# A change to a kernel

A Trainium2 kernel in raw Bass. Each change is traced through the code before it is run; then its result is given, and at the end why.

## The inputs

From the reference program:

~~~python
D_MODEL = 1024
BATCH = 1
SEQ = 256
DEPTH = 2
DEC_BATCH = 8
DEC_SEQ = 1
PAST_LEN = 2048
PAGE_SIZE = 128
D_MIX = 2 * D_MODEL
ML_WIDTH = 3 * D_MIX // 8
ML_HEADS = 6
ML_DH = ML_WIDTH // ML_HEADS
SSD_WIDTH = 3 * D_MIX // 8
SSD_HEADDIM = 64
SSD_HEADS = SSD_WIDTH // SSD_HEADDIM
SSD_STATE = 128
SSD_GROUPS = 2
SSD_CONV_DIM = SSD_WIDTH + 2 * SSD_GROUPS * SSD_STATE
CONV_W = 4
RET_WIDTH = D_MIX // 4
RET_HEADS = 4
RET_DH = RET_WIDTH // RET_HEADS
ROPE_BASE = 10000.0
CHUNK = 128
MEM_LEN = 256
CA_HEADS = 4
CA_DH = D_MODEL // CA_HEADS
D_FF = 11 * D_MODEL // 4
N_EXPERTS = 8
TOP_K = 2
D_EXPERT = D_FF // 2
N_DENSE = (DEPTH + 1) // 2
N_MOE = DEPTH // 2
D_IN_PROJ = 4 * ML_WIDTH + 2 * ML_HEADS + SSD_WIDTH + SSD_CONV_DIM + SSD_HEADS + 4 * RET_WIDTH
EPS = 1e-6
kernel_name = 'hybrid_mlstm_ssd_retention_decoder_step'
~~~

The reference program's inputs, by name, type and shape:

~~~text
x_prompt: float32 [1, 256, 1024]
x_sample: float32 [8, 1, 1024]
state_mlstm_c: float32 [2, 8, 6, 128, 128]
state_mlstm_n: float32 [2, 8, 6, 128]
state_mlstm_m: float32 [2, 8, 6]
state_ssd_conv: float32 [2, 8, 3, 1280]
state_ssd: float32 [2, 8, 12, 64, 128]
state_ret: float32 [2, 8, 4, 128, 128]
cache_mem_k: float32 [2, 8, 256, 4, 256]
cache_mem_v: float32 [2, 8, 256, 4, 256]
mem_prompt: float32 [1, 256, 1024]
norm_mix: float32 [2, 1024]
w_in: float32 [2, 1024, 7192]
ml_i_bias: float32 [2, 6]
ml_f_bias: float32 [2, 6]
ml_norm: float32 [2, 768]
ssd_conv_w: float32 [2, 4, 1280]
ssd_conv_b: float32 [2, 1280]
ssd_dt_bias: float32 [2, 12]
ssd_a_log: float32 [2, 12]
ssd_d: float32 [2, 12]
ssd_norm: float32 [2, 768]
ret_norm: float32 [2, 512]
w_out: float32 [2, 2048, 1024]
norm_ca: float32 [2, 1024]
norm_mem: float32 [2, 1024]
w_ca_q: float32 [2, 1024, 1024]
w_ca_k: float32 [2, 1024, 1024]
w_ca_v: float32 [2, 1024, 1024]
w_ca_o: float32 [2, 1024, 1024]
norm_ffn: float32 [2, 1024]
ffn_w_gate: float32 [1, 1024, 2816]
ffn_w_up: float32 [1, 1024, 2816]
ffn_w_down: float32 [1, 2816, 1024]
moe_w_router: float32 [1, 1024, 8]
moe_w_gate: float32 [1, 8, 1024, 1408]
moe_w_up: float32 [1, 8, 1024, 1408]
moe_w_down: float32 [1, 8, 1408, 1024]
norm_final: float32 [1024]
~~~

## The kernel

This version passes the check below. Parts that the changes do not touch are left out, as marked.

~~~python
from contextlib import ExitStack
import numpy as np
import concourse.bass as bass
from concourse import mybir
F32 = mybir.dt.float32
F32R = mybir.dt.float32r
ALU = mybir.AluOpType
ACT = mybir.ActivationFunctionType
AX = mybir.AxisListType
P = 128
D_MODEL, SEQ, DEPTH, NB = 1024, 256, 2, 8
PAST_LEN = 2048
KT = D_MODEL // P
NT = SEQ + NB
NH, SH, RH = 6, 12, 4
SP = SH // 2
NE, TOP_K = 8, 2
MEM, CAH = 256, 4
F_TILES = 11
CONV_T = 10
SQ_TILES = 2
EPS = 1e-6
MASKED = -30000.0
# ... lines 24 to 32 stand in the diff
BLOCK = 2048
PIECE, BUFS, AHEAD = BLOCK // 2, 4, 3
IN_BLOCKS, IN_ITERS, PEEL = 28, 7, 2
GU_BLOCKS, DOWN_BLOCKS = F_TILES, KT
PAIR_BLOCKS, PAIR_EMPTY = 2 * (GU_BLOCKS + DOWN_BLOCKS), 2
PAIR_PIECES = 2 * PAIR_BLOCKS
DOWN_REST = (F_TILES - KT) * P
G_MIX, G_CA, G_MEM, G_FFN, G_ML, G_SSD, G_RET, CONV_B, CONV_K, D_SKIP = 0, 8, 16, 24, 32, 38, 44, 48, 58, 98
N_PAR = 104
C_ID, C_MASK, C_ONES, C_EPS, N_FIRST = 0, 128, 256, 384, 386
# ... lines 43 to 57 left out
class Ring:
    def __init__(self):
        self.used, self.at, self.piece, self.i, self.half = [0] * SLOTS, 0, 0, None, 0
    def block(self):
        if self.at in EMPTY_PLACES:
            self.at += PAIR_EMPTY
        s = self.at % SLOTS
        self.at, self.used[s] = self.at + 1, self.used[s] + 1
        return s, self.before(s)
    def before(self, s):
# ... lines 68 to 75 stand in the diff
        self.half, self.piece = 1 - self.half, self.piece + 1
        return out
    def begin(self, blocks):
        self.pieces, self.per, self.first, self.start = 2 * blocks, slot_uses(blocks), list(self.used), self.piece
    def end(self, iters):
        self.used = [b + iters * (u - b) for b, u in zip(self.first, self.used)]
        self.piece = self.start + iters * self.pieces
# ... lines 83 to 90 stand in the diff
    if ROUNDS[l] == 1:
        for ee in range(2):
            expert(None, ee)
    else:
        r.begin(PAIR_BLOCKS)
        with eng.Fori(0, ROUNDS[l]) as i:
            r.i = i
            if st:
# ... lines 99 to 104 left out
def program(nc, t):
    with ExitStack() as ctx:
        def sb(name, cols, rows=P, dt=F32):
            return ctx.enter_context(nc.sbuf_tensor(name, [rows, cols], dt))
        def view(name, cols, dt, offset):
            return nc.alloc_sbuf_tensor_at(name, [P, cols], dt, offset=offset)
        def sem(name):
            return ctx.enter_context(nc.semaphore(name))
        base = (nc.sbuf_base + 31) // 32 * 32
        arena = sb("arena", (2 * KT + N_PROJ) * NT + 8)
        hT, hH, hL = view("hT", KT * NT, F32, base), view("hH", KT * NT, F32R, base), view("hL", KT * NT, F32R, base + 4 * KT * NT)
        nrm = view("nrm", 2 * KT * NT, F32, base)
        proj, projR = (view(n_, N_PROJ * NT, dt, base + 8 * KT * NT) for n_, dt in (("proj", F32), ("projR", F32R)))
        wH, wL = sb("wH", BUFS * PIECE, dt=F32R), sb("wL", BUFS * PIECE, dt=F32R)
        ring = sb("ring", SLOTS * BLOCK)
# ... lines 120 to 135 left out
        gI = proj[0:6, (N_PROJ - 1) * NT:N_PROJ * NT]
# ... lines 137 to 154 left out
        sml = sb("sml", 64)
        ps = ctx.enter_context(nc.psum_tensor("ps", [P, 8 * 512], F32))
        dma_const, dma_small, dma_tables, dma_out = sem("dma_const"), sem("dma_small"), sem("dma_tables"), sem("dma_out")
        landed = [sem(f"landed{s}") for s in range(SLOTS)]
# ... lines 159 to 164 left out
        gate_sum, lin_free = sem("gate_sum"), [sem("lin_free0"), sem("lin_free1")]
# ... lines 166 to 183 left out
        mem_full, mem_high, mem_low, v_turn, v_turned = (sem(n) for n in ("mem_full", "mem_high", "mem_low", "v_turn", "v_turned"))
        o_high, o_low = sem("o_high"), sem("o_low")
        ca_scores, ca_max, ca_exp, ca_p, ca_pt, ca_ptc, ca_o, ca_oc = (sem(n) for n in (
            "ca_scores", "ca_max", "ca_exp", "ca_p", "ca_pt", "ca_ptc", "ca_o", "ca_oc"))
        cs_zero, cs_q, cs_k, cs_max, cs_exp, cs_p, cs_back, cs_backc, cs_v, cs_o, cs_turn, cs_oc = (sem(n) for n in (
# ... lines 189 to 194 left out
        def bank(b, lo=0, n=512, rows=P, r0=0):
            return ps[r0:r0 + rows, b * 512 + lo:b * 512 + lo + n]
        def tile(buf, i, lo=0, n=NT, rows=P):
            return buf[0:rows, i * NT + lo:i * NT + lo + n]
        def tiles3(buf, i, n, lo=0, w=NT):
            return buf[:, i * NT:(i + n) * NT].rearrange("p (k t) -> p k t", k=n)[:, :, lo:lo + w]
        def c(at, n=P, rows=P):
# ... lines 202 to 204 left out
        def slot(s, lo=0, n=BLOCK):
            return ring[:, s * BLOCK + lo:s * BLOCK + lo + n]
        def state(u):
            return stream[:, (u % STATE_SLOTS) * 1024:(u % STATE_SLOTS + 1) * 1024]
        def unit_bc(u):
            if u < NH:
                tiles = (proj, K_ML + u), (proj, Q_ML + u)
            elif u < NH + SP:
# ... lines 213 to 219 left out
        def split_high(act, r):
            s, landed_before, half, q, buf = r.next_piece()
            act.wait_ge(landed[s], landed_before * 16 + 16)
            if r.i is not None or q >= BUFS:
                act.wait_ge(piece_done, q + (1 - BUFS))
            act.activation(wH[:, buf * PIECE:(buf + 1) * PIECE], slot(s, half * PIECE, PIECE), ACT.Copy).then_inc(hi_ready, 1)
        def split_low(dve, r):
            s, _, half, q, buf = r.next_piece()
            dve.wait_ge(hi_ready, q + 1)
            dve.tensor_tensor(wL[:, buf * PIECE:(buf + 1) * PIECE], slot(s, half * PIECE, PIECE),
                              f32(wH[:, buf * PIECE:(buf + 1) * PIECE]), ALU.subtract).then_inc(lo_ready, 1)
        ident, ones = c(C_ID), c(C_ONES)
        mW, mS, mVK, mKW, mEM, mDN = (hT[:, a:b] for a, b in (
            (0, 384), (384, 768), (768, 1280), (1280, 1536), (1536, 1792), (1792, 2048)))
        sXD, sXT, sS, sXW, sY, sBT = (hT[:, a:b] for a, b in (
            (0, 264), (264, 520), (520, 1288), (1288, 1544), (1544, 1800), (1800, 2056)))
        sL = tmp[:, 0:768]
        dP = tmp[:, 1024:1536]
        caP, caPT = conv[:, 0:512], conv[:, 1024:1536]
        csQ, csPM, csP, csO = tmp[:, 0:2 * 1024], tmp[:, 0:2 * 1024], conv[:, 1536:1792], conv[:, 1792:2048]
        combT, combM, combB = conv[0:8, 1024:1024 + NT], conv[0:8, 1300:1300 + NT], conv[:, 1600:1600 + NT]
# ... lines 241 to 247 stand in the diff
        LAYER_PIECE = [0, q + ROUNDS[0] * PAIR_PIECES]
        NORMS = 4
        POST = ((Q_ML, NH, 1, G_ML, 10, 2), (Z, SP, 3, G_SSD, 0, 0), (Q_R, RH, 1, G_RET, 6, 2))
        block = ctx.enter_context(nc.Block())
        @block.sync
        def _(sp):
            r = Ring()
            free = [None] * SLOTS
            def load(src, n=BLOCK, by=None, wrap=0):
                q = r.piece
                s, _ = r.block()
                if r.i is None:
                    if free[s]:
                        sp.wait_ge(*free[s])
                    value = q + 2
                else:
                    sp.wait_ge(lo_ready, r.i * r.pieces + max(free[s][1], wrap))
                    value = q + 2
                free[s] = by or (lo_ready, value)
                if by is None:
                    r.piece += 2
                sp.dma_start(slot(s, 0, n), src).then_inc(landed[s], 16)
# ... lines 270 to 273 left out
            def expert(e, first):
                gu, down = (t[k].rearrange("e b p n -> p (e b) n") for k in ("w_gu", "w_down"))
                for j in range(GU_BLOCKS):
                    load(gu[:, bass.ds(e * GU_BLOCKS + j, 1), :], wrap=wraps[j] if first and j < SLOTS else 0)
                for j in range(DOWN_BLOCKS):
                    load(down[:, bass.ds(e * DOWN_BLOCKS + j, 1), :], F_TILES * P)
            for l in range(DEPTH):
                w_in = t["w_in"][l].rearrange("b p n -> p b n")
                for j in range(PEEL * SLOTS):
                    load(t["w_in"][l, j])
                    if l == 0 and j == SLOTS - 1:
                        sp.dma_start(const[:, N_FIRST:N_CONST], t["const"][:, N_FIRST:N_CONST]).then_inc(dma_tables, 16)
                r.begin(SLOTS)
                with sp.Fori(PEEL, IN_ITERS) as i:
                    r.i = i - PEEL
                    for j in range(SLOTS):
                        load(w_in[:, bass.ds(i * SLOTS + j, 1), :], wrap=r.start - 2 * SLOTS + 2 * j + 2)
                r.end(IN_ITERS - PEEL)
# ... lines 292 to 304 stand in the diff
                wraps = []
                for j in range(SLOTS):
                    place = j + PAIR_BLOCKS + PAIR_EMPTY - SLOTS
                    while place >= PAIR_BLOCKS:
                        place -= SLOTS
                    wraps.append(first_piece + 2 * (place - PAIR_BLOCKS) + 2)
                if l == 0:
                    for e in range(2):
                        expert(e, e == 0)
                else:
                    r.begin(PAIR_BLOCKS)
# ... lines 316 to 322 left out
            for j in range(2):
                load(t["w_in"][0, j])
# ... lines 325 to 330 left out
            for s in range(SLOTS):
                sp.wait_ge(landed[s], 16 * r.used[s])
        @block.tensor
        def _(pe):
            r = Ring()
            def lin_bank(n):
                if n >= 2:
                    pe.wait_ge(lin_free[n % 2], n // 2)
                return n % 2
            def norm_sum(k, src, w=NT, s0=0):
                for j in range(KT):
                    if j % SQ_TILES == 0:
                        pe.wait_ge(sq_ready, (k * KT + j) // SQ_TILES + 1)
                    ins = pe.matmul(bank(6, 0, w), ones, tile(src, s0 + j, 0, w), start=j == 0, stop=j == KT - 1)
                ins.then_inc(ss_ready, 1)
            def product(dst, high, low, kts=KT, k0=0, k_all=KT, ready=0):
                _, _, _, q, buf = r.next_piece()
                pe.wait_ge(lo_ready, q + 1)
                for k in range(kts):
# ... lines 350 to 352 left out
                    pe.matmul(dst, wh, high(k0 + k), start=k0 + k == 0, stop=False)
                    pe.matmul(dst, wh, low(k0 + k), start=False, stop=False)
                    ins = pe.matmul(dst, wl, high(k0 + k), start=False, stop=k0 + k == k_all - 1)
                ins.then_inc(piece_done, 1)
            def tiles_out(name, l, js, high, low, w=NT, halves=1):
                for j in js:
                    b = lin_bank(l * LIN + lin_of[name] + j)
                    for half in range(halves):
                        product(bank(b, 0, w), high, low, k0=half * KT, k_all=halves * KT)
# ... lines 362 to 372 left out
            for l in range(DEPTH):
                L0 = l * LIN
# ... lines 375 to 389 left out
                with pe.Fori(PEEL, IN_ITERS) as i:
                    r.i = i - PEEL
                    for j in range(per):
                        n = n0 + j
                        pe.wait_ge(lin_free[n % 2], i * (per // 2) + n // 2)
# ... lines 395 to 410 left out
                for n in (n0 + N_PROJ - 2, n0 + N_PROJ - 1):
                    pe.wait_ge(lin_free[n % 2], n // 2 + 1)
# ... lines 413 to 433 left out
                def ml_a(h):
# ... lines 435 to 439 left out
                    pe.matmul(bank(4, 0, SEQ), ident[0:6, h:h + 1].to_broadcast([6, P]), negm[:, :], start=True, stop=True).then_inc(ml_gates, 1)
# ... lines 441 to 468 left out
                for j in range(SP):
# ... lines 470 to 498 left out
                    for hh in range(2):
                        dst = ps[64 * hh:64 * hh + 64, 4 * 512:4 * 512 + SEQ]
# ... lines 501 to 525 left out
                for k, (_, nt, per, _, s0, b0) in enumerate(POST):
# ... lines 527 to 535 left out
                highs = [Y_HI[0] + h for h in range(NH)] + [Y_HI[1] + j for j in range(SP)] + [Y_HI[2] + h for h in range(RH)]
                pe.wait_ge(post_rs, 3 * l + 2)
                for j in range(KT):
                    b = lin_bank(L0 + lin_of["out"] + j)
                    for half in range(2):
                        if j == 0:
                            pe.wait_ge(post_low, 3 * l + 2 + half)
                        product(bank(b, 0, NT), lambda k: tile(projR, highs[k]), lambda k: tile(projR, lows[k]), k0=half * KT, k_all=2 * KT)
# ... lines 544 to 564 stand in the diff
                    s, before = r.block()
                    pe.wait_ge(landed[s], 16 * before + 16)
                    kc = slot(s)
                    for kk in range(2):
                        for h in range(CAH):
                            q0 = kk * 1024 + (h * NB + b) * HROWS
# ... lines 571 to 616 stand in the diff
                ins.then_inc(cs_turn, 1)
                pe.wait_ge(o_low, l + 1)
                tiles_out("o", l, range(KT), lambda k: tile(projR, CA_OH + k), lambda k: tile(projR, CA_O + k))
                norm_sum(l * NORMS + 3, hT)
                moe = l % 2 == 1
                if moe:
                    for tt, (lo, w) in enumerate(((0, P), (P, P), (SEQ, NB))):
                        for k in range(KT):
# ... lines 625 to 629 left out
                    for tt, (lo, w) in enumerate(((0, P), (P, P), (SEQ, NB))):
                        ins = pe.transpose(bank(7, 64 + lo, w, NE), lg[0:w, tt * NE:(tt + 1) * NE], ident[0:w, 0:w])
# ... lines 632 to 634 left out
                for n in (L0 + LIN - 2, L0 + LIN - 1):
                    pe.wait_ge(lin_free[n % 2], n // 2 + 1)
                def expert(i, ee):
# ... lines 638 to 649 left out
                    for j in range(KT):
# ... lines 651 to 655 left out
                        product(dst, lambda k: tile(projR, FF_H + k), lambda k: tile(projR, FF_L + k), k_all=F_TILES)
                        if j == 0:
                            pe.wait_ge(gu_low, at(F_TILES, gu0 + F_TILES))
                        product(dst, lambda k: tile(projR, FF_H + k), lambda k: tile(projR, FF_L + k), F_TILES - KT, KT, F_TILES)
                rounds(pe, r, l, expert)
            norm_sum(DEPTH * NORMS, hT)
        @block.scalar
        def _(act):
# ... lines 664 to 669 left out
            def squares(src, sq, w=NT, s0=0, q0=0):
                for j in range(0, KT, SQ_TILES):
                    act.activation(tiles3(sq, q0 + j, SQ_TILES, 0, w), tiles3(src, s0 + j, SQ_TILES, 0, w), ACT.Square).then_inc(sq_ready, 1)
            def inverse_rms(k, w=NT):
                act.wait_ge(ss_ready, k + 1)
                st(act.activation(rstd[:, 0:w], bank(6, 0, w), ACT.Ln, bias=eps, scale=1.0 / D_MODEL))
                act.activation(rstd[:, 0:w], rstd[:, 0:w], ACT.Exp, scale=-0.5).then_inc(rs_ready, 1)
# ... lines 677 to 679 left out
            def high(k, js=range(KT)):
                for j in js:
                    act.wait_ge(h_full, k * KT + j + 1)
                    act.activation(tile(hH, j), tile(tmp, j), ACT.Copy).then_inc(h_high, 1)
            def take(n, q, dst, src, ahead=True):
                if ahead:
                    split_high(act, r)
                act.wait_ge(piece_done, q + 1)
                act.activation(dst, src, ACT.Copy).then_inc(lin_free[n % 2], 1)
            for l in range(DEPTH):
                L0 = l * LIN
                Q0 = LAYER_PIECE[l]
# ... lines 692 to 700 left out
                for j in range(2 * SLOTS * PEEL):
                    take(n0 + j, Q0 + j, tile(proj, j), bank((n0 + j) % 2, 0, NT))
                    if j == 1:
                        act.wait_ge(gate_abs, l + 1)
                        act.activation(spu[:, :], spa[:, :], ACT.Exp, scale=-1.0).then_inc(gate_exp, 1)
# ... lines 706 to 709 left out
                    elif j == 2 * SLOTS * PEEL - 1:
                        act.wait_ge(gate_rows, l + 1)
                        act.activation(smR[:, :], smR[:, :], ACT.Exp)
                        act.activation(small[:, 8:16], lda[:, SEQ:NT], ACT.Exp).then_inc(gate_sexp, 1)
                r.begin(SLOTS)
                with act.Fori(PEEL, IN_ITERS) as i:
                    r.i = i - PEEL
                    for j in range(2 * SLOTS):
                        n = n0 + j
                        split_high(act, r)
                        act.wait_ge(piece_done, i * (2 * SLOTS) + (Q0 + j + 1))
                        act.activation(proj[:, bass.ds(i * (2 * SLOTS * NT) + j * NT, NT)], bank(n % 2, 0, NT), ACT.Copy).then_inc(lin_free[n % 2], 1)
                r.end(IN_ITERS - PEEL)
                for n in (n0 + N_PROJ - 2, n0 + N_PROJ - 1):
                    act.wait_ge(lin_free[n % 2], n // 2 + 1)
                act.activation(proj[:, K_ML * NT:V_ML * NT], proj[:, K_ML * NT:V_ML * NT], ACT.Copy, scale=P ** -0.5)
                act.activation(proj[:, K_R * NT:(K_R + RH) * NT], proj[:, K_R * NT:(K_R + RH) * NT], ACT.Copy, scale=P ** -0.5).then_inc(k_scaled, 1)
                act.preload_act_table_set("natural_log_exp_and_others")
                def post_squares(group):
                    y0, nt, _, _, s0, _ = group
                    act.activation(nrm[:, s0 * NT:(s0 + nt) * NT], proj[:, y0 * NT:(y0 + nt) * NT], ACT.Square).then_inc(post_sq, 1)
                act.wait_ge(gate_cols_in, l + 1)
                for h in range(NH):
# ... lines 733 to 742 left out
                    act.activation(mVK, bank(5), ACT.Copy).then_inc(ml_w, 1)
# ... lines 744 to 754 left out
                    act.activation(npr[:, h:h + 1], bank(7, P, 1), ACT.Copy).then_inc(ml_state, 1)
                for j in range(SP):
                    n = l * SP + j
                    if j % 3 == 0:
                        act.wait_ge(ssd_cb, 2 * l + j // 3 + 1)
                        act.activation(sBT, bank(3, 0, SEQ), ACT.Copy)
# ... lines 761 to 763 left out
                    for hh in range(2):
                        for q, (lo, hi) in enumerate(((0, P), (P, SEQ), (SEQ, 384))):
                            col = 18 + 12 * q + 2 * j + hh
                            ins = act.activation(sL[:, hh * 384 + lo:hh * 384 + hi], bank(6 + hh, lo, hi - lo), ACT.Exp, bias=gcol[:, col:col + 1])
                    act.wait_ge(ssd_turned, n + 1)
                    act.activation(sXT, bank(5, 0, SEQ), ACT.Copy).then_inc(ssd_w, 1)
# ... lines 770 to 773 left out
                    act.activation(tile(proj, V_ML + j, 0, P), bank(5, SEQ, P), ACT.Copy).then_inc(ssd_state, 1)
                for h in range(RH):
                    n = l * RH + h
                    act.wait_ge(ret_scores, n + 1)
                    act.activation(mVK, bank(5), ACT.Copy).then_inc(ret_vk, 1)
                    act.wait_ge(ret_num, n + 1)
                    act.activation(tile(proj, Q_R + h, 0, SEQ), bank(6, 0, SEQ), ACT.Copy)
                    act.activation(tile(proj, K_R + h, 0, P), bank(7, 0, P), ACT.Copy).then_inc(ret_h, 1)
# ... lines 782 to 785 left out
                for k, (_, nt, per, _, s0, b0) in enumerate(POST):
                    act.wait_ge(post_ss, 3 * l + k + 1)
                    for g in range(nt // per):
                        ins = act.activation(tile(nrm, s0 + g), bank(b0 + g, 0, NT), ACT.Ln, bias=eps, scale=1.0 / (per * P))
# ... lines 790 to 795 left out
                    act.activation(rs, rs, ACT.Exp, scale=-0.5).then_inc(post_rs, 1)
                act.wait_ge(dma_out, 16 * (OUTS * l + OUTS - 2))
                for k, (y0, nt, _, _, _, _) in enumerate(POST):
                    act.wait_ge(post_y, 3 * l + k + 1)
                    act.activation(projR[:, Y_HI[k] * NT:(Y_HI[k] + nt) * NT], proj[:, y0 * NT:(y0 + nt) * NT], ACT.Copy).then_inc(post_high, 1)
                for j in range(2 * KT):
                    split_high(act, r)
                    if j == 5:
                        act.wait_ge(mem_in, 16 * (l + 1))
                        squares(proj, proj, MEM, CA_MEM, CA_MEMN)
                    elif j == 9:
                        inverse_rms(l * NORMS + 1, MEM)
                    elif j == 14:
                        act.wait_ge(mem_full, l + 1)
# ... lines 810 to 852 stand in the diff
                act.activation(tiles3(proj, CA_O, KT, SEQ, NB).rearrange("p (h d) t -> p d h t", d=2)[:, 1],
                               bank(7, P, P).rearrange("p (h t) -> p h t", h=CAH)[:, :, 0:NB], ACT.Copy).then_inc(cs_oc, 1)
                act.wait_ge(cs_oc, l + 1)
                act.wait_ge(ca_oc, (l + 1) * CAH)
                act.activation(projR[:, CA_OH * NT:(CA_OH + KT) * NT], proj[:, CA_O * NT:(CA_O + KT) * NT], ACT.Copy).then_inc(o_high, 1)
                for j in range(KT):
                    split_high(act, r)
                act.wait_ge(x_ready, 3 * l + 2)
                norm(l * NORMS + 3)
                high(3 * l + 2)
                if l % 2 == 1:
                    act.wait_ge(rt_max, 1)
                    act.activation(conv[:, 24:48], conv[:, 24:48], ACT.Exp).then_inc(rt_exp, 1)
                act.wait_ge(dma_out, 16 * OUTS * (l + 1))
                def expert(i, ee):
# ... lines 868 to 870 left out
                    q0 = Q0 + piece_of["ffn"] + ee * (PAIR_PIECES // 2)
                    for f in range(F_TILES):
                        split_high(act, r)
                        split_high(act, r)
# ... lines 875 to 879 left out
                        act.activation(tile(projR, FF_H + f), full[f % 2], ACT.Copy).then_inc(gu_high, 1)
                    for j in range(KT):
                        for _ in range(2):
                            split_high(act, r)
# ... lines 884 to 886 left out
            norm(DEPTH * NORMS)
        @block.vector
        def _(dve):
# ... lines 890 to 894 left out
            def scale(k, src, dst, gain, w=NT, s0=0, d0=0):
# ... lines 896 to 899 left out
            def low(k_h, js=range(KT)):
                for j in js:
                    dve.wait_ge(h_high, k_h * KT + j + 1)
                    dve.tensor_tensor(tile(hL, j), tile(tmp, j), f32(tile(hH, j)), ALU.subtract).then_inc(h_ready, 1)
# ... lines 904 to 910 left out
            def add_to_x(n, q, j, pieces):
# ... lines 912 to 914 left out
                dve.tensor_tensor(tile(xT, j), bank(n % 2, 0, NT), tile(xT, j), ALU.add).then_inc(lin_free[n % 2], 1)
                if j == KT - 1:
                    for k in (n - 1, n):
                        dve.wait_ge(lin_free[k % 2], k // 2 + 1)
# ... lines 919 to 921 left out
            for l in range(DEPTH):
                L0 = l * LIN
                Q0 = LAYER_PIECE[l]
                norm(l * NORMS, lambda j: pcol(l, G_MIX + j), 3 * l)
                def gates():
# ... lines 927 to 933 left out
                    dve.tensor_scalar(spx[:, NT:2 * NT], bank(b, 0, NT, 12, 64), hpar[64:76, 3 * l:3 * l + 1], None, ALU.add).then_inc(lin_free[b], 1)
                    yield
                    dve.wait_ge(lin_free[b], n // 2 + 1)
# ... lines 937 to 1044 left out
                dve.tensor_tensor(r3(yT2[:, :]), nn, tiles3(proj, Q_ML, NH, SEQ, NB), ALU.mult).then_inc(nq_ready, 1)
# ... lines 1046 to 1048 left out
                dve.reciprocal(rden[:, :], rden[:, :]).then_inc(nden_done, 1)
# ... lines 1050 to 1133 left out
                def post_low_parts(k):
# ... lines 1135 to 1137 left out
                    dve.tensor_tensor(projR[:, a:z], proj[:, a:z], f32(projR[:, Y_HI[k] * NT:(Y_HI[k] + nt) * NT]), ALU.subtract).then_inc(post_low, 1)
                for k, (y0, nt, per, gain, s0, _) in enumerate(POST):
# ... lines 1140 to 1148 left out
                        post_low_parts(1)
                post_low_parts(2)
                for j in range(KT):
                    add_to_x(L0 + lin_of["out"] + j, Q0 + piece_of["out"] + 2 * j + 1, j, 2)
                    if j == 5:
                        for ins in scale(l * NORMS + 1, proj, proj, lambda j: pcol(l, G_MEM + j), MEM, CA_MEM, CA_MEMN):
                            last = ins
                        last.then_inc(mem_full, 1)
# ... lines 1157 to 1170 stand in the diff
                    st(dve.tensor_reduce(sml[:, 4:6], bank(2).rearrange("p (a m) -> p a m", a=2), AX.X, ALU.max))
                    dve.tensor_scalar(sml[:, 0:2], sml[:, 4:6], -1.0 / 16, None, ALU.mult).then_inc(ca_max, 1)
                    dve.wait_ge(ca_exp, n + 1)
                    st(dve.reciprocal(sml[:, 6:8], sml[:, 2:4]))
# ... lines 1175 to 1186 stand in the diff
                a, z = CA_O * NT, (CA_O + KT) * NT
                dve.tensor_tensor(projR[:, a:z], proj[:, a:z], f32(projR[:, CA_OH * NT:(CA_OH + KT) * NT]), ALU.subtract).then_inc(o_low, 1)
                for j in range(KT):
                    add_to_x(L0 + lin_of["o"] + j, Q0 + piece_of["o"] + j, j, 1)
                norm(l * NORMS + 3, lambda j: pcol(l, G_FFN + j), 3 * l + 2)
                moe = l % 2 == 1
                if moe:
                    T3 = 3 * NE
# ... lines 1195 to 1200 left out
                    st(dve.tensor_reduce(conv[:, 48:51], l3, AX.X, ALU.max))
# ... lines 1202 to 1211 left out
                    st(dve.tensor_reduce(conv[:, 512:536], gt.rearrange("p (t j) -> p t j", j=NE), AX.X, ALU.add))
# ... lines 1213 to 1216 left out
                    st(dve.tensor_reduce(conv[:, 48:51], w3, AX.X, ALU.add))
                    st(dve.reciprocal(conv[:, 48:51], conv[:, 48:51]))
# ... lines 1219 to 1223 left out
                def expert(i, ee):
                    def at(per, n):
                        return n if i is None else i * (2 * per) + n
                    gu0, q0 = l * 2 * F_TILES + ee * F_TILES, Q0 + piece_of["ffn"] + ee * (PAIR_PIECES // 2)
                    if moe:
                        dve.tensor_scalar(combM, combT, const[0:NE, bass.ds(i * 2 + (C_ID + ee), 1)], None, ALU.mult).then_inc(ex_mask, 1)
                    for f in range(F_TILES):
                        split_low(dve, r)
                        split_low(dve, r)
# ... lines 1233 to 1241 left out
                        dve.tensor_tensor(tile(projR, FF_L + f), full[f % 2], f32(tile(projR, FF_H + f)), ALU.subtract).then_inc(gu_low, 1)
# ... lines 1243 to 1252 left out
        def _(pool):
# ... lines 1254 to 1258 left out
            for l in range(DEPTH):
# ... lines 1260 to 1265 left out
                for k in range(CONV_T):
                    u, y = tile(proj, XBC + k), tile(conv, k)
                    n = l * LIN + lin_of["in"] + XBC + k
                    pool.wait_ge(lin_free[n % 2], n // 2 + 1)
# ... lines 1270 to 1312 left out
                for u in range(UNITS):
# ... lines 1314 to 1323 left out
                    if u == NH:
                        pool.wait_ge(ml_state, (l + 1) * NH)
                        pool.dma_start(t["o_np"][l], npr[:, :]).then_inc(dma_out, 16)
                        pool.dma_start(t["o_pst"][l, :, 0:NH, :], tiles3(proj, K_ML, NH, 0, P)).then_inc(dma_out, 16)
                    if u == NH + SP:
                        pool.wait_ge(ssd_state, (l + 1) * SP)
                        pool.dma_start(t["o_pst"][l, :, NH:NH + SP, :], tiles3(proj, V_ML, SP, 0, P)).then_inc(dma_out, 16)
                output_gate(2)
                pool.wait_ge(ret_h, (l + 1) * RH)
                pool.dma_start(t["o_pst"][l, :, NH + SP:UNITS, :], tiles3(proj, K_R, RH, 0, P)).then_inc(dma_out, 16)
# ... lines 1334 to 1342 stand in the diff
                for n in (l * LIN + lin_of["q"] + 6, l * LIN + lin_of["q"] + 7):
                    pool.wait_ge(lin_free[n % 2], n // 2 + 1)
                qs = tiles3(proj, CA_Q, KT, SEQ, NB).rearrange("p (h k) b -> p k h b", k=2)
                for kk in range(2):
# ... lines 1347 to 1352 stand in the diff
    s = u % STATE_SLOTS
    per = len([q for q in range(UNITS) if q % STATE_SLOTS == s])
    return l * per + u // STATE_SLOTS + 1
def constants():
    f = np.float32
    k = np.zeros((P, N_CONST), f)
    idx = np.arange(P)
    k[:, C_ID:C_ID + P] = np.eye(P, dtype=f)
# ... lines 1361 to 1368 left out
    for at, v in ((C_COS, np.cos(ang)), (C_SIN, np.sin(ang))):
# ... lines 1370 to 1405 left out
        for at, name in ((G_MIX, "norm_mix"), (G_CA, "norm_ca"), (G_MEM, "norm_mem"), (G_FFN, "norm_ffn"), (G_ML, "ml_norm"),
                         (G_SSD, "ssd_norm"), (G_RET, "ret_norm"), (CONV_B, "ssd_conv_b")):
# ... lines 1408 to 1486 left out
~~~

## The check

Each version is built for the chip and then run in the instruction-level simulator with its race detector on. The run must end, and the outputs must be finite and agree with the reference within bounds. A version can fail by a data race, a semaphore race, a deadlock, NaN or inf, wrong values, a read of memory that it has not written, or a refusal by the build. The simulator fills memory that was never written with NaN and refuses most reads of bytes that still belong to an earlier tile. The race detector takes semaphore waits and drains, with what follows from them, as order. Queue order serves between TensorE's matmuls and transposes, except in the row-tile case below; on another engine it does not order a compute instruction's write after an earlier compute instruction's read, whatever the distance. It also counts as data races, when nothing orders them, two engines on one PSUM bank and 32-partition quadrant, reads included; two matmuls from different row tiles of one tiling mode into one bank and quadrant; and two Pool instructions in which different Q7 cores both read or both write the same 16 partitions, the cores being counted from each operand's start partition. A wait on an engine's compute instruction covers its earlier compute instructions. Most reads of SBUF or PSUM bytes last written under another tensor's name are refused, padding included.

## Change 1, to the kernel above

~~~diff
--- before.py
+++ after.py
@@ -24,9 +24,9 @@
 XBC, Q_R, K_R, Q_ML, K_ML, V_ML, O_ML, Z, V_R, G_R, N_PROJ = 0, 10, 14, 18, 24, 30, 36, 42, 48, 52, 56
 IN_ORDER = ((XBC, 30), (Q_R, 40), (K_R, 44), (Q_ML, 0), (K_ML, 6), (V_ML, 12), (O_ML, 18), (Z, 24), (V_R, 48), (G_R, 52))
 B_T, C_T = 6, 8
-CA_Q, CA_K, CA_VT, CA_V, CA_O = 0, 8, 16, 24, 32
+CA_Q, CA_K, CA_VT, CA_V, CA_O = 0, 8, 16, 24, 0
 HROWS = 32
-CA_MEM, CA_MEMN, CA_MEMH = 30, 48, 30
+CA_MEM, CA_MEMN, CA_MEMH = 34, 48, 34
 CA_OH, FF_H, FF_L = 40, 0, 11
 Y_HI = (K_ML, XBC, K_R)
 SLOTS = 4
@@ -68,8 +68,8 @@
         return self.used[s] - 1 if self.i is None else self.i * self.per[s] + (self.used[s] - 1)
     def next_piece(self):
         if self.half == 0:
-            if self.at in CACHE_PLACES:
-                self.at, self.used = self.at + 2 * NB, [u + 2 * NB // SLOTS for u in self.used]
+            while self.at in CACHE_PLACES:
+                self.block()
             self.s, _ = self.block()
         q = self.piece if self.i is None else self.i * self.pieces + self.piece
         out = self.s, self.before(self.s), self.half, q, self.piece % BUFS
@@ -83,8 +83,10 @@
         self.i = None
 def slot_uses(blocks):
     return [len([b for b in range(blocks) if b % SLOTS == s]) for s in range(SLOTS)]
-LAYER_PLACES = [SLOTS * (PEEL + 1) + KT + 3 * 4 + 2 * NB + 4 + PAIR_BLOCKS + PAIR_EMPTY for l in range(DEPTH)]
-CACHE_PLACES = [sum(LAYER_PLACES[0:l]) + SLOTS * (PEEL + 1) + KT + 3 * 4 for l in range(DEPTH)]
+ATTEND = "kkwk" + "kkwk" + "kkwv" + "vvwv" + "vvvv"
+LAYER_PLACES = [SLOTS * (PEEL + 1) + KT + 2 * 4 + len(ATTEND) + 4 + PAIR_BLOCKS + PAIR_EMPTY for l in range(DEPTH)]
+ATTEND_AT = [sum(LAYER_PLACES[0:l]) + SLOTS * (PEEL + 1) + KT + 2 * 4 for l in range(DEPTH)]
+CACHE_PLACES = [at + n for at in ATTEND_AT for n, kind in enumerate(ATTEND) if kind != "w"]
 EMPTY_PLACES = [sum(LAYER_PLACES[0:l + 1]) - PAIR_EMPTY for l in range(DEPTH)]
 ROUNDS = [1, NE // 2]
 def rounds(eng, r, l, expert, st=None, steps=0):
@@ -241,7 +243,7 @@
         sig, full = [tile(tmp, i) for i in range(2)], [tile(tmp, 2 + i) for i in range(2)]
         lg = conv[:, 0:24]
         lin_of, piece_of, n, q = {}, {}, 0, 0
-        for name, k, pieces in (("gates", 1, 0), ("in", N_PROJ, 1), ("out", KT, 2), ("memk", KT, 1), ("memv", KT, 1), ("q", KT, 1), ("o", KT, 1)):
+        for name, k, pieces in (("gates", 1, 0), ("in", N_PROJ, 1), ("out", KT, 2), ("memk", KT, 1), ("q", KT, 1), ("memv", KT, 1), ("o", KT, 1)):
             lin_of[name], piece_of[name] = n, q
             n, q = n + k, q + k * pieces
         LIN, piece_of["ffn"] = n, q
@@ -292,13 +294,19 @@
                 free = [(lo_ready, r.piece - 2 * SLOTS + 2 * j + 2) for j in range(SLOTS)]
                 for j in range(KT):
                     load(t["w_out"][l, j])
-                for name in ("w_k", "w_v", "w_q"):
+                for name in ("w_k", "w_q"):
                     for j in range(4):
                         load(t[name][l, j])
-                for b in range(NB):
-                    load(t["kc"][l, b], by=(cs_k, l * NB + b + 1))
-                for b in range(NB):
-                    load(t["vc"][l, b], by=(cs_v, l * NB + b + 1))
+                nth = {"k": 0, "v": 0, "w": 0}
+                for kind in ATTEND:
+                    b = nth[kind]
+                    if kind == "k":
+                        load(t["kc"][l, b], by=(cs_k, l * NB + b + 1))
+                    elif kind == "v":
+                        load(t["vc"][l, b], by=(cs_v, l * NB + b + 1))
+                    else:
+                        load(t["w_v"][l, b])
+                    nth[kind] = b + 1
                 for j in range(4):
                     load(t["w_o"][l, j])
                 first_piece = r.piece
@@ -544,21 +552,17 @@
                     if j == 3:
                         norm_sum(l * NORMS + 1, proj, MEM, CA_MEMN)
                 pe.wait_ge(mem_low, l + 1)
-                for name, js in (("memk", range(2)), ("memk", range(2, KT)), ("memv", range(KT))):
-                    tiles_out(name, l, js, lambda k: tile(projR, CA_MEMH + k, 0, MEM), lambda k: tile(projR, CA_MEMN + k, 0, MEM), MEM)
-                    if js == range(2):
-                        norm_sum(l * NORMS + 2, hT)
-                for n in (L0 + lin_of["memv"] + 6, L0 + lin_of["memv"] + 7):
-                    pe.wait_ge(lin_free[n % 2], n // 2 + 1)
-                for mt in range(2):
-                    for k in range(KT):
-                        ins = pe.transpose(bank(2 + 2 * mt + k // 4, k % 4 * P, P), tile(proj, CA_VT + k, mt * P, P), ident)
-                ins.then_inc(v_turn, 1)
+                def mem_high_part(k):
+                    return tile(projR, CA_MEMH + k, 0, MEM)
+                def mem_low_part(k):
+                    return tile(projR, CA_MEMN + k, 0, MEM)
+                tiles_out("memk", l, range(2), mem_high_part, mem_low_part, MEM)
+                norm_sum(l * NORMS + 2, hT)
+                tiles_out("memk", l, range(2, KT), mem_high_part, mem_low_part, MEM)
                 pe.wait_ge(h_ready, (3 * l + 2) * KT)
                 tiles_out("q", l, range(KT), h_high_part, h_low_part)
                 for n in (L0 + lin_of["q"] + 6, L0 + lin_of["q"] + 7):
                     pe.wait_ge(lin_free[n % 2], n // 2 + 1)
-                pe.wait_ge(v_turned, l + 1)
                 def key_cache(b):
                     if b == 0:
                         pe.wait_ge(cs_q, l + 1)
@@ -571,46 +575,87 @@
                             ins = pe.matmul(bank(5, 0, MEM, HROWS, HROWS * h), csQ[:, q0:q0 + HROWS], kc[:, (2 * h + kk) * MEM:(2 * h + kk + 1) * MEM],
                                             start=(b, kk) == (0, 0), stop=(b, kk) == (NB - 1, 1))
                     ins.then_inc(cs_k, 1)
-                for b in range(CAH):
-                    key_cache(b)
-                for h in range(CAH):
+                def value_cache(b):
+                    s, before = r.block()
+                    pe.wait_ge(landed[s], 16 * before + 16)
+                    vc = slot(s)
+                    for mt in range(2):
+                        for h in range(CAH):
+                            p0 = ((mt * CAH + h) * NB + b) * HROWS
+                            ins = pe.matmul(bank(5, 0, 2 * P, HROWS, HROWS * h), csPM[:, p0:p0 + HROWS], vc[:, mt * D_MODEL + 2 * h * P:mt * D_MODEL + (2 * h + 2) * P],
+                                            start=(b, mt) == (0, 0), stop=(b, mt) == (NB - 1, 1))
+                    ins.then_inc(cs_v, 1)
+                def ca_score(h):
                     n = l * CAH + h
                     if h:
-                        pe.wait_ge(ca_oc, n)
+                        pe.wait_ge(ca_exp, n)
                     for qt in range(2):
                         for kk in range(2):
                             ins = pe.matmul(bank(2, qt * MEM, MEM), tile(proj, CA_Q + 2 * h + kk, qt * P, P),
                                             tile(proj, CA_K + 2 * h + kk, 0, MEM), start=kk == 0, stop=kk == 1)
                     ins.then_inc(ca_scores, 1)
-                    key_cache(CAH + h)
-                    pe.wait_ge(ca_p, n + 1)
-                    for mt in range(2):
-                        for qt in range(2):
-                            ins = pe.transpose(bank(3, mt * SEQ + qt * P, P), caP[:, qt * MEM + mt * P:qt * MEM + (mt + 1) * P], ident)
-                    ins.then_inc(ca_pt, 1)
+                def ca_value(h):
+                    n = l * CAH + h
                     pe.wait_ge(ca_ptc, n + 1)
+                    pe.wait_ge(v_turned, n + 1)
+                    if h:
+                        pe.wait_ge(ca_oc, n)
                     for dt in range(2):
                         for mt in range(2):
                             v0 = CA_V * NT + mt * D_MODEL + (2 * h + dt) * P
                             ins = pe.matmul(bank(4, dt * SEQ, SEQ), proj[:, v0:v0 + P], caPT[:, mt * SEQ:(mt + 1) * SEQ],
                                             start=mt == 0, stop=mt == 1)
                     ins.then_inc(ca_o, 1)
+                def mem_value(h):
+                    tiles_out("memv", l, (2 * h, 2 * h + 1), mem_high_part, mem_low_part, MEM)
+                def turns(h):
+                    n = l * CAH + h
+                    pe.wait_ge(ca_p, n + 1)
+                    for mt in range(2):
+                        for qt in range(2):
+                            ins = pe.transpose(bank(3, mt * SEQ + qt * P, P), caP[:, qt * MEM + mt * P:qt * MEM + (mt + 1) * P], ident)
+                    ins.then_inc(ca_pt, 1)
+                    for n in (L0 + lin_of["memv"] + 2 * h, L0 + lin_of["memv"] + 2 * h + 1):
+                        pe.wait_ge(lin_free[n % 2], n // 2 + 1)
+                    for mt in range(2):
+                        for dt in range(2):
+                            ins = pe.transpose(bank(6, mt * 2 * P + dt * P, P), tile(proj, CA_VT + 2 * h + dt, mt * P, P), ident)
+                    ins.then_inc(v_turn, 1)
+                ca_score(0)
+                key_cache(0)
+                key_cache(1)
+                mem_value(0)
+                key_cache(2)
+                turns(0)
+                ca_score(1)
+                key_cache(3)
+                key_cache(4)
+                ca_value(0)
+                mem_value(1)
+                key_cache(5)
+                turns(1)
+                ca_score(2)
+                key_cache(6)
+                key_cache(7)
+                ca_value(1)
+                mem_value(2)
+                turns(2)
                 pe.wait_ge(cs_p, l + 1)
                 for mt in range(2):
                     ins = pe.transpose(bank(7, mt * P, P), csP[:, mt * P:(mt + 1) * P], ident)
                 ins.then_inc(cs_back, 1)
+                ca_score(3)
+                ca_value(2)
                 pe.wait_ge(cs_backc, l + 1)
-                pe.wait_ge(ca_oc, (l + 1) * CAH)
-                for b in range(NB):
-                    s, before = r.block()
-                    pe.wait_ge(landed[s], 16 * before + 16)
-                    vc = slot(s)
-                    for mt in range(2):
-                        for h in range(CAH):
-                            p0 = ((mt * CAH + h) * NB + b) * HROWS
-                            ins = pe.matmul(bank(2, 0, 2 * P, HROWS, HROWS * h), csPM[:, p0:p0 + HROWS], vc[:, mt * D_MODEL + 2 * h * P:mt * D_MODEL + (2 * h + 2) * P],
-                                            start=(b, mt) == (0, 0), stop=(b, mt) == (NB - 1, 1))
-                    ins.then_inc(cs_v, 1)
+                for b in range(3):
+                    value_cache(b)
+                mem_value(3)
+                value_cache(3)
+                turns(3)
+                value_cache(4)
+                ca_value(3)
+                for b in range(5, NB):
+                    value_cache(b)
                 pe.wait_ge(cs_o, l + 1)
                 for dt in range(2):
                     ins = pe.transpose(bank(7, dt * P, P), csO[:, dt * P:(dt + 1) * P], ident)
@@ -810,43 +855,60 @@
                         act.activation(tiles3(projR, CA_MEMH, KT, 0, MEM), tiles3(proj, CA_MEMN, KT, 0, MEM), ACT.Copy).then_inc(mem_high, 1)
                 act.wait_ge(x_ready, 3 * l + 1)
                 squares(xT, hT)
-                for name, at in (("memk", CA_K), ("memv", CA_VT)):
-                    for j in range(KT):
-                        n = L0 + lin_of[name] + j
-                        take(n, Q0 + piece_of[name] + j, tile(proj, at + j, 0, MEM), bank(n % 2, 0, MEM))
-                        if name == "memk" and j == 2:
-                            inverse_rms(l * NORMS + 2)
-                        if name == "memk" and j >= 4:
-                            high(3 * l + 1, range(2 * (j - 4), 2 * (j - 3)))
-                act.wait_ge(v_turn, l + 1)
-                for mt in range(2):
-                    v0 = CA_V * NT + mt * D_MODEL
-                    ins = act.activation(proj[:, v0:v0 + D_MODEL], ps[:, (2 + 2 * mt) * 512:(4 + 2 * mt) * 512], ACT.Copy)
-                ins.then_inc(v_turned, 1)
+                for j in range(KT):
+                    n = L0 + lin_of["memk"] + j
+                    take(n, Q0 + piece_of["memk"] + j, tile(proj, CA_K + j, 0, MEM), bank(n % 2, 0, MEM))
+                    if j == 2:
+                        inverse_rms(l * NORMS + 2)
+                    if 4 <= j < 7:
+                        high(3 * l + 1, range(3 * (j - 4), min(KT, 3 * (j - 3))))
                 for j in range(KT):
                     n = L0 + lin_of["q"] + j
-                    take(n, Q0 + piece_of["q"] + j, tile(proj, CA_Q + j), bank(n % 2, 0, NT), j < KT - AHEAD)
-                for h in range(CAH):
-                    n = l * CAH + h
-                    act.wait_ge(ca_max, n + 1)
+                    take(n, Q0 + piece_of["q"] + j, tile(proj, CA_Q + j), bank(n % 2, 0, NT), j < KT - 1)
+                def ca_softmax(h):
+                    act.wait_ge(ca_max, l * CAH + h + 1)
                     for qt in range(2):
                         ins = act.activation(caP[:, qt * MEM:(qt + 1) * MEM], bank(2, qt * MEM, MEM), ACT.Exp, bias=sml[:, qt:qt + 1],
                                              scale=1.0 / 16, accum_out=sml[:, 2 + qt:3 + qt])
                     ins.then_inc(ca_exp, 1)
+                def ca_out(h):
+                    act.wait_ge(ca_o, l * CAH + h + 1)
+                    act.activation(tiles3(proj, CA_O + 2 * h, 2, 0, SEQ), bank(4).rearrange("p (a t) -> p a t", a=2), ACT.Copy).then_inc(ca_oc, 1)
+                def take_values(h):
+                    for j in (2 * h, 2 * h + 1):
+                        n = L0 + lin_of["memv"] + j
+                        take(n, Q0 + piece_of["memv"] + j, tile(proj, CA_VT + j, 0, MEM), bank(n % 2, 0, MEM), False)
+                def ca_turned(h):
+                    n = l * CAH + h
                     act.wait_ge(ca_pt, n + 1)
+                    if h:
+                        act.wait_ge(ca_o, n)
                     act.activation(caPT, bank(3), ACT.Copy).then_inc(ca_ptc, 1)
-                    act.wait_ge(ca_o, n + 1)
-                    act.activation(tiles3(proj, CA_O + 2 * h, 2, 0, SEQ), bank(4).rearrange("p (a t) -> p a t", a=2), ACT.Copy).then_inc(ca_oc, 1)
-                act.wait_ge(cs_max, l + 1)
-                act.activation(csP, bank(5, 0, MEM), ACT.Exp, bias=sml[:, 8:9], scale=1.0 / 16, accum_out=sml[:, 9:10]).then_inc(cs_exp, 1)
-                act.wait_ge(cs_back, l + 1)
-                act.wait_ge(cs_k, (l + 1) * NB)
-                act.activation(csPM.rearrange("p (a c) -> p a c", a=2 * CAH)[:, :, 0:HROWS * NB:HROWS + 1],
-                               bank(7, 0, SEQ).rearrange("p (a b) -> p a b", a=2 * CAH)[:, :, 0:NB], ACT.Copy).then_inc(cs_backc, 1)
+                    act.wait_ge(v_turn, n + 1)
+                    vs = proj[:, CA_V * NT:CA_V * NT + 2 * D_MODEL].rearrange("p (m d) -> p m d", m=2)[:, :, 2 * h * P:(2 * h + 2) * P]
+                    act.activation(vs, bank(6).rearrange("p (m d) -> p m d", m=2), ACT.Copy).then_inc(v_turned, 1)
+                for h in range(CAH):
+                    ca_softmax(h)
+                    if h:
+                        ca_out(h - 1)
+                    if h == 2:
+                        act.wait_ge(cs_max, l + 1)
+                        act.activation(csP, bank(5, 0, MEM), ACT.Exp, bias=sml[:, 8:9], scale=1.0 / 16, accum_out=sml[:, 9:10]).then_inc(cs_exp, 1)
+                    take_values(h)
+                    ca_turned(h)
+                    if h < CAH - 1:
+                        for _ in range(2):
+                            split_high(act, r)
+                    if h == 2:
+                        act.wait_ge(cs_back, l + 1)
+                        act.wait_ge(cs_k, (l + 1) * NB)
+                        act.activation(csPM.rearrange("p (a c) -> p a c", a=2 * CAH)[:, :, 0:HROWS * NB:HROWS + 1],
+                                       bank(7, 0, SEQ).rearrange("p (a b) -> p a b", a=2 * CAH)[:, :, 0:NB], ACT.Copy).then_inc(cs_backc, 1)
+                ca_out(CAH - 1)
                 for _ in range(AHEAD):
                     split_high(act, r)
                 act.wait_ge(cs_v, (l + 1) * NB)
-                act.activation(csO, bank(2, 0, 2 * P), ACT.Copy).then_inc(cs_o, 1)
+                act.activation(csO, bank(5, 0, 2 * P), ACT.Copy).then_inc(cs_o, 1)
                 act.wait_ge(cs_turn, l + 1)
                 act.activation(tiles3(proj, CA_O, KT, SEQ, NB).rearrange("p (h d) t -> p d h t", d=2)[:, 0],
                                bank(7, 0, P).rearrange("p (h t) -> p h t", h=CAH)[:, :, 0:NB], ACT.Copy)
@@ -1157,14 +1219,12 @@
                 dve.wait_ge(mem_high, l + 1)
                 dve.tensor_tensor(tiles3(projR, CA_MEMN, KT, 0, MEM), tiles3(proj, CA_MEMN, KT, 0, MEM),
                                   f32(tiles3(projR, CA_MEMH, KT, 0, MEM)), ALU.subtract).then_inc(mem_low, 1)
-                for j in range(2 * KT):
+                for j in range(2 * KT - 1):
                     split_low(dve, r)
                     if j == 3:
                         norm(l * NORMS + 2, lambda j: pcol(l, G_CA + j))
-                    if 6 <= j < 10:
-                        low(3 * l + 1, range(2 * (j - 6), 2 * (j - 5)))
-                for j in range(KT - AHEAD):
-                    split_low(dve, r)
+                    if 4 <= j < 7:
+                        low(3 * l + 1, range(3 * (j - 4), min(KT, 3 * (j - 3))))
                 for h in range(CAH):
                     n = l * CAH + h
                     dve.wait_ge(ca_scores, n + 1)
@@ -1175,12 +1235,16 @@
                     for qt in range(2):
                         ins = dve.tensor_scalar(caP[:, qt * MEM:(qt + 1) * MEM], caP[:, qt * MEM:(qt + 1) * MEM], sml[:, 6 + qt:7 + qt], None, ALU.mult)
                     ins.then_inc(ca_p, 1)
-                dve.wait_ge(cs_k, (l + 1) * NB)
-                st(dve.tensor_reduce(sml[:, 10:11], bank(5, 0, MEM), AX.X, ALU.max))
-                dve.tensor_scalar(sml[:, 8:9], sml[:, 10:11], -1.0 / 16, None, ALU.mult).then_inc(cs_max, 1)
-                dve.wait_ge(cs_exp, l + 1)
-                st(dve.reciprocal(sml[:, 11:12], sml[:, 9:10]))
-                dve.tensor_scalar(csP, csP, sml[:, 11:12], None, ALU.mult).then_inc(cs_p, 1)
+                    if h == 2:
+                        dve.wait_ge(cs_k, (l + 1) * NB)
+                        st(dve.tensor_reduce(sml[:, 10:11], bank(5, 0, MEM), AX.X, ALU.max))
+                        dve.tensor_scalar(sml[:, 8:9], sml[:, 10:11], -1.0 / 16, None, ALU.mult).then_inc(cs_max, 1)
+                        dve.wait_ge(cs_exp, l + 1)
+                        st(dve.reciprocal(sml[:, 11:12], sml[:, 9:10]))
+                        dve.tensor_scalar(csP, csP, sml[:, 11:12], None, ALU.mult).then_inc(cs_p, 1)
+                    if h < CAH - 1:
+                        for _ in range(2):
+                            split_low(dve, r)
                 for _ in range(AHEAD):
                     split_low(dve, r)
                 dve.wait_ge(o_high, l + 1)
@@ -1334,9 +1398,6 @@
                 pool.wait_ge(dma_out, 16 * (OUTS * l + OUTS - 2))
                 pool.wait_ge(post_y, 3 * (l + 1))
                 pool.dma_start(tiles3(proj, CA_MEM, KT, 0, MEM), t["mem"]).then_inc(mem_in, 16)
-                pool.wait_ge(v_turn, l + 1)
-                pool.dma_start(t["o_mk"][l], tiles3(proj, CA_K, KT, 0, MEM)).then_inc(dma_out, 16)
-                pool.dma_start(t["o_mv"][l], tiles3(proj, CA_VT, KT, 0, MEM)).then_inc(dma_out, 16)
                 pool.wait_ge(h_ready, (3 * l + 2) * KT)
                 pool.memset(csQ, 0.0).then_inc(cs_zero, 1)
                 pool.wait_ge(cs_zero, l + 1)
@@ -1347,6 +1408,9 @@
                     at = csQ[:, kk * 1024:(kk + 1) * 1024].rearrange("p (h c) -> p h c", h=CAH)[:, :, 0:HROWS * NB:HROWS + 1]
                     ins = pool.tensor_copy(at, qs[:, kk])
                 ins.then_inc(cs_q, 1)
+                pool.dma_start(t["o_mk"][l], tiles3(proj, CA_K, KT, 0, MEM)).then_inc(dma_out, 16)
+                pool.wait_ge(v_turn, CAH * (l + 1))
+                pool.dma_start(t["o_mv"][l], tiles3(proj, CA_VT, KT, 0, MEM)).then_inc(dma_out, 16)
                 pool.wait_ge(dma_out, 16 * OUTS * (l + 1))
 OUTS = 11
 def state_count(l, u):
~~~

### Trace

1. The diff, hunk by hunk.
 - Constants: CA_O 32→0 (onto CA_Q); CA_MEM and CA_MEMH 30→34.
 - `next_piece`: skips cache places one at a time.
 - ATTEND, LAYER_PLACES, CACHE_PLACES: 20 interleaved ring places.
 - `lin_of`/`piece_of`: memk, q, memv, o.
 - SP: w_k, w_q, then kc, w_v and vc interleaved.
 - PE: per-head value products, V transposes in bank 6, cached values in bank 5, new order.
 - ACT: per-head takes, `ca_turned`, csP and csPM inside the head loop, new split counts.
 - DVE: 15 splits, `low` in threes, cached softmax at h == 2.
 - Pool: o_mk and o_mv issued later; the early v_turn wait goes.

2. Do the tiles overlap? CA_V starts at 24·264 = 6336 and takes 2048 columns, ending at 8384. CA_MEMH starts at 34·264 = 8976, so V can be written while memory operands are still read. CA_MEMN is 48..55. CA_MEM 34..41 covers V_ML's last two tiles and O_ML; Pool first waits `dma_out` for 9 of the 11 outputs and `post_y` for all three groups. The "out" operands are highs 24..29, 0..5, 14..17 and the y0 tiles 18..23, 42..47, 10..13: none in 34..41. CA_OH 40..47 overlaps MEMH 40, 41, but `o_high` follows ACT's `take_values(3)`, which waits for the last memv piece.

3. Does CA_O at 0 destroy queries? `ca_out(h)` writes tiles 2h, 2h+1, columns 0:256, after `ca_o` of head h. PE issued score h before value h, and a wait covers PE's earlier instructions, so those reads are done. Score 3 reads tiles 6, 7, while out(2) writes 4, 5. Pool reads columns 256:264, disjoint until the final ACT writes. These follow cs_turn, and PE waited `cs_q` before the cached keys. Names: Q and O are both written as proj, and `o_high` reads proj. Closed.

4. Do the rings agree? Places: k k w k, k k w k, k k w v, v v w v, v v v v: 8 k, 4 w, 8 v. LAYER_PLACES was 12+8+12+16+4 and is now 12+8+8+20+4, the same 52 before the pair places. PE consumes kc0, kc1, mv0, kc2; kc3, kc4, mv1, kc5; kc6, kc7, mv2, then vc0, vc1, vc2, mv3, vc3, vc4 to vc7, which matches. One w block gives two pieces, just the two tiles of `mem_value`. ACT and DVE skip k and v through `self.block()`, raising the right slot's use count. SP calls block for every load, in the same order.

5. Are split counts right? ACT: 8 in memk, 7 in q, 2 after each of heads 0..2, then 3: 24. DVE: 15+6+3 = 24. Before: ACT 8+8+5+3, also 24. With three pieces already ahead, the q takes end having split memv0 and memv1; heads 0, 1, 2 add memv2–3, 4–5, 6–7. Each is available for the next `mem_value`. wL reuse is protected because hi_ready comes after ACT's `piece_done` wait.

6. Can the earlier `low` calls deadlock? DVE split j is memk piece j+3. After j = 3 (memk6, split in ACT take 3) it norms; ACT issued inverse_rms after take 2. After take 4 ACT does high 0..2, and DVE after j = 4 (memk7, split in take 4) does low 0..2. Then 3..5, then 6, 7. Take 4 needs memk4, which DVE split at j = 1. All eight highs finish, so PE's h_ready wait `(3 * l + 2) * KT` is met before q.

7. Run the attention, head 0. PE score0 needs lin_free of q6 and q7; DVE has finished its 15 splits; ca_max, ca_exp, ca_p follow. ACT take_values(0) needs memv0, 1: PE passes kc0, kc1 after Pool's cs_q, then mv0. turns(0) needs ca_p and ACT's lin_free; ca_turned(0) then runs and the splits of memv2, 3 need w_v1 at place 6, whose slot follows place 2. Earlier places 4 and 5 need kc0, kc1 consumed, already true. No circle.

8. Middle and last heads. At h = 2 PE runs score2, kc6, kc7, value1, so out(1) proceeds and cs_k reaches 8(l+1). DVE gives cs_max, ACT cs_exp, DVE cs_p, then memv6, 7 splits. PE runs mv2, turns2, csP transposes. ACT's split of memv6 needs place 14: places 11, 12, 13 wait for kc5, kc6, kc7, and 14 for memv5. ACT then meets cs_back and gives cs_backc before softmax(3). PE's score3 and value2 need only ca_exp, ca_ptc, v_turned and out(1), all earlier on ACT. Then vc0..2, mv3, vc3, turns3, vc4, value3. ACT splits w_o0 at place 20, after vc4; value3 needs ca_turned(3), issued before that split. It closes.

9. PSUM banks. Bank 2: score h waits ca_exp of h−1, itself after DVE's max. Bank 3: turns(h) follows value(h−1), which waited ca_ptc. Bank 4: value(h) waits ca_oc. Bank 6: turns(h) follows value(h−1), which waited v_turned; norm_sum 2 was read by ACT before later lin_free increments PE waited on. Bank 5: cached values start after cs_backc, issued after ACT's exp read, which follows DVE's max. Value and key groups do not overlap there, and head slices are separate quadrants; the Trainium skill's PSUM page states that first_mm clears a bank by quadrants written. Bank 7: csO transposes follow cs_o, after the csPM read. HROWS-wide outputs differ in column tile, not row tile.

10. SBUF buffers. caP: softmax(h) follows ca_max, hence score h, hence turns(h−1), which read it. caPT: ca_turned(h) waits `ca_o` n, value h−1. sml 2:4 is rewritten only after ca_max, which follows DVE's reciprocal. csPM overwrites csQ after all cs_k; both use 8 strides of 256 with step 33, so off-positions stay zero. V columns: bank 6 is mt·256+dt·128, copied to m·1024+2h·128, as value reads `mt * D_MODEL + (2 * h + dt) * P`.

11. Pool's removed wait. The csQ memset still waits h_ready, after every high and low read of tmp. o_mk follows the lin_free wait on q6, q7, later on ACT than the memk takes. o_mv waits v_turn 4(l+1), after PE's lin_free waits on memv6, 7. Nothing rewrites 8..23 before ACT's `dma_out` wait for 11(l+1). lin_free: memv and q still occupy even runs of eight, and o's DVE increments follow PE's lin_bank waits.

12. Forecast: no fault found. The riskiest new access is the bank 5 reuse by cached values while the key softmax may still read; `pe.wait_ge(cs_backc, l + 1)` closes it. Left-out lines of POST and add_to_x carry the remaining uncertainty. The version should pass.

Verdict before the run: it passes the check (chance of passing: 86 in 100).

### Result

The version passed the check.

## Why change 1 passed

A near version deadlocked:

~~~text
DeadlockException: Deadlock detected!
simulate(): machine quiescent with 35 timeline(s) still parked — deadlock:
  core 0 I-11015: parked on SemWait { wait: SyncWait { sync_type: semaphore, id: 106, ant_name: Some("landed2"), wait_mode: sem_ge_imm, wait_value: Some(208), wait_reg: None }, receive_overhead_ns: 4 }
  core 0 I-13960: parked on SemWait { wait: SyncWait { sync_type: semaphore, id: 108, ant_name: Some("hi_ready"), wait_mode: sem_ge_imm, wait_value: Some(91), wait_reg: None }, receive_overhead_ns: 7 }
[cut]
~~~

From that version to this one (the hunks that bear on the fault; one other is left out):

~~~diff
--- before.py
+++ after.py
@@ -865,5 +865,5 @@
                 for j in range(KT):
                     n = L0 + lin_of["q"] + j
-                    take(n, Q0 + piece_of["q"] + j, tile(proj, CA_Q + j), bank(n % 2, 0, NT))
+                    take(n, Q0 + piece_of["q"] + j, tile(proj, CA_Q + j), bank(n % 2, 0, NT), j < KT - 1)
                 def ca_softmax(h):
                     act.wait_ge(ca_max, l * CAH + h + 1)
@@ -878,5 +878,5 @@
                     for j in (2 * h, 2 * h + 1):
                         n = L0 + lin_of["memv"] + j
-                        take(n, Q0 + piece_of["memv"] + j, tile(proj, CA_VT + j, 0, MEM), bank(n % 2, 0, MEM), j < KT - AHEAD)
+                        take(n, Q0 + piece_of["memv"] + j, tile(proj, CA_VT + j, 0, MEM), bank(n % 2, 0, MEM), False)
                 def ca_turned(h):
                     n = l * CAH + h
@@ -897,4 +897,7 @@
                     take_values(h)
                     ca_turned(h)
+                    if h < CAH - 1:
+                        for _ in range(2):
+                            split_high(act, r)
                     if h == 2:
                         act.wait_ge(cs_back, l + 1)
@@ -1217,5 +1220,5 @@
                 dve.tensor_tensor(tiles3(projR, CA_MEMN, KT, 0, MEM), tiles3(proj, CA_MEMN, KT, 0, MEM),
                                   f32(tiles3(projR, CA_MEMH, KT, 0, MEM)), ALU.subtract).then_inc(mem_low, 1)
-                for j in range(2 * KT):
+                for j in range(2 * KT - 1):
                     split_low(dve, r)
                     if j == 3:
@@ -1240,6 +1243,6 @@
                         st(dve.reciprocal(sml[:, 11:12], sml[:, 9:10]))
                         dve.tensor_scalar(csP, csP, sml[:, 11:12], None, ALU.mult).then_inc(cs_p, 1)
-                    for j in (2 * h, 2 * h + 1):
-                        if j < KT - AHEAD:
+                    if h < CAH - 1:
+                        for _ in range(2):
                             split_low(dve, r)
                 for _ in range(AHEAD):
~~~

It could most easily have broken where ACT splits weights ahead of the copies that release PE. SP issues loads in order, and kc3 and kc4 come before the second w_v block. kc3's slot is freed by `cs_k` of kc0, which PE reaches only after ACT copies q7.

With three pieces already ahead, `j < KT - 1` stops the q takes at memv1, in the first w_v block. Pieces memv2 and memv3 are split only after `ca_turned(0)`, when PE has consumed kc0 to kc2.

The near version's q7 take split memv2 before its copy, so ACT, SP and PE waited in a circle. The message fits layer 0:

- landed2 at 208 is 13 uses of slot 2: 7 input, 2 w_out, 2 w_k/w_q, then attention places 2 and 6. Place 6 is the second w_v block.
- hi_ready 91 is DVE waiting for piece 90: 56 + 16 + 8 + 8 + 2, which is memv2.

The near version's `take_values` held a second such circle (not run): memv4 split before the memv1 copy, with its block queued behind kc6, which needs kc3 consumed after `turns(0)`. The False argument and the later pairs of splits remove it; DVE's counts match. The rule comes from the code's in-order queues and waits.

On a chip. No chip run of this version is shown, and a pass in the simulator leaves that open.

The trace in hindsight. The forecast was right. Steps 5, 7 and 8 decide it: the q takes end at memv1, and each later pair of splits finds its earlier ring places released. Step 12 named the bank 5 reuse as riskiest; the near run broke at the split schedule instead, which steps 5, 7 and 8 had closed. Step 2's list of "out" operands takes the low parts to be the y0 tiles, although the definition of `lows` is left out. The pass settles that doubt and the one about the POST and `add_to_x` lines for this checker only.

To carry over. When cache and weight blocks are interleaved in one in-order load ring, check for every prefetch wait placed before a copy that no earlier load in the ring needs a consumer which that copy releases.
